# A change to a kernel

A Trainium2 kernel in Tile. Each change is traced through the code before it is run; then its result is given, and at the end why.

## The inputs

From the reference program:

~~~python
D_MODEL = 2048
BATCH = 1
SEQ = 512
DEPTH = 1
PLE_DIM = 256
A_HEADS = 16
A_KV_GROUPS = 4
A_REP = A_HEADS // A_KV_GROUPS
HEAD_DIM = 64
A_WIDTH = A_HEADS * HEAD_DIM
A_KV_WIDTH = A_KV_GROUPS * HEAD_DIM
CMP_LEN = 32
CMP_STRIDE = 16
CMP_RATIO = CMP_LEN // CMP_STRIDE
SEL_BLOCK = 64
SEL_TOP_N = 16
WINDOW = 512
Q_BLOCK = 128
FORCE_BONUS = 1000.0
B_WIDTH = D_MODEL // 2
B_GROUPS = 8
B_GROUP_DIM = B_WIDTH // B_GROUPS
B_CHUNK = 128
N_BRANCHES = 2
NEG = -1e30
EPS = 1e-6
IN_SPLITS = [A_WIDTH,
             6 * A_KV_WIDTH,
             3 * A_HEADS,
             A_WIDTH,
             2 * B_WIDTH,
             B_WIDTH,
             N_BRANCHES * D_MODEL]
IN_WIDTH = int(sum(IN_SPLITS))
SPLIT_IDX = [int(c) for c in np.cumsum(IN_SPLITS)[:-1]]
kernel_name = "hybrid_nsa_gmlp_gated_block"
_drawn_inputs = setup_inputs
def setup_inputs(seed: int = 0) -> dict:
    key = jax.random.key(seed)
    ks = jax.random.split(key, 24)
    f32 = jnp.float32
    nrm = lambda k, shape, sc: jax.random.normal(k, shape, f32) * sc
    L = DEPTH
    return {
        "x": nrm(ks[0], (BATCH, SEQ, D_MODEL), 1.0),
        "p": nrm(ks[1], (DEPTH, BATCH, SEQ, PLE_DIM), 1.0),
        "norm_g": 1.0 + nrm(ks[2], (L, D_MODEL), 0.05),
        "w_in": nrm(ks[3], (L, D_MODEL, IN_WIDTH), D_MODEL ** -0.5),
        "cmp_pe_k": nrm(ks[4], (L, CMP_LEN, HEAD_DIM), 0.1),
        "cmp_w1_k": nrm(ks[5], (L, CMP_LEN, HEAD_DIM, HEAD_DIM), (CMP_LEN * HEAD_DIM) ** -0.5),
        "cmp_w2_k": nrm(ks[6], (L, HEAD_DIM, HEAD_DIM), HEAD_DIM ** -0.5),
        "cmp_pe_v": nrm(ks[7], (L, CMP_LEN, HEAD_DIM), 0.1),
        "cmp_w1_v": nrm(ks[8], (L, CMP_LEN, HEAD_DIM, HEAD_DIM), (CMP_LEN * HEAD_DIM) ** -0.5),
        "cmp_w2_v": nrm(ks[9], (L, HEAD_DIM, HEAD_DIM), HEAD_DIM ** -0.5),
        "ln_v_g": 1.0 + nrm(ks[10], (L, B_WIDTH), 0.05),
        "ln_v_b": nrm(ks[11], (L, B_WIDTH), 0.02),
        "sgu_w": nrm(ks[12], (L, B_GROUPS, B_CHUNK, B_CHUNK), B_CHUNK ** -0.5),
        "sgu_b": 1.0 + nrm(ks[13], (L, B_GROUPS, B_CHUNK), 0.05),
        "w_up_a": nrm(ks[14], (L, A_WIDTH, D_MODEL), A_WIDTH ** -0.5),
        "w_up_b": nrm(ks[15], (L, B_WIDTH, D_MODEL), B_WIDTH ** -0.5),
        "w_out": nrm(ks[16], (L, D_MODEL, D_MODEL), D_MODEL ** -0.5),
        "w_ple": nrm(ks[17], (L, PLE_DIM, D_MODEL), PLE_DIM ** -0.5),
        "w_ple_gate": nrm(ks[18], (L, D_MODEL, D_MODEL), D_MODEL ** -0.5),
        "final_g": 1.0 + nrm(ks[19], (D_MODEL,), 0.05),
    }
def setup_inputs(seed=0):
    import zlib
    import numpy as np
    out = dict(_drawn_inputs(seed))
    spreads = {}
    factors = {'norm_g': 2.693,
     'cmp_pe_k': 8.0,
     'cmp_w1_k': 4.451,
     'cmp_w2_k': 4.421,
     'cmp_pe_v': 21.044,
     'ln_v_g': 8.0,
     'ln_v_b': 33.621,
     'sgu_b': 6.026}
    for name, (base, spread) in spreads.items():
        noise = np.random.default_rng([zlib.crc32(name.encode()), seed]).standard_normal(out[name].shape)
        drawn = base * np.exp(spread * noise) if base else spread * noise
        out[name] = __import__('jax').numpy.asarray(drawn.astype(out[name].dtype))
    for name, factor in factors.items():
        out[name] = (out[name] * factor).astype(out[name].dtype)
    return out
~~~

## The kernel

This version passes the check below. Parts that the changes do not touch are left out, as marked.

~~~python
import math
from collections import deque
from contextlib import ExitStack
from functools import partial
import numpy as np
import concourse.bass as bass
import concourse.tile as tile
from concourse import mybir
from concourse._compat import with_exitstack
from concourse.masks import make_identity
F32 = mybir.dt.float32
F32R = mybir.dt.float32r
# ... lines 13 to 16 left out
PSUM = bass.MemoryType.PSUM
P = 128
S = 512
D = 2048
TT = S // P
# ... lines 22 to 24 left out
HD = 64
# ... lines 26 to 31 left out
class Job:
    def __init__(self, name, kind, w, c0, cols, kt, act, evac, banks=None, tail=0, c2=None, order=("15", "63", "7", "24"), sums=None,
                 bank_of=None, reload=False, wide=None):
        self.name, self.kind, self.w, self.c0, self.cols, self.kt = name, kind, w, c0, cols, kt
        self.act, self.evac, self.banks, self.tail = act, evac, banks, tail
        self.c2 = c0 + cols if kind == "S" and c2 is None else c2
        self.order, self.sums, self.reload = order, sums, reload
# ... lines 39 to 61 left out
def probe(nc, banks, w, f, ident):
    lo, up = slice(0, 64), slice(64, 128)
    rows = (lo, up)
    def full(n):
        for i in range(n):
            nc.tensor.matmul(banks[0], w[:, i, :P], w[:, i + 1], start=True, stop=True)
    def turns(n):
        for i in range(n):
            for b, h in zip((0, 1), rows):
                nc.tensor.transpose(banks[b][:, i * 64:i * 64 + 64], f[h, i * P:i * P + P], ident[h, h])
    def rows_64(n):
        for i in range(n):
            for b, h in zip((0, 1), rows):
                nc.tensor.matmul(banks[b], w[h, i, :P], w[h, i + 1], start=True, stop=True)
# ... lines 76 to 84 left out
def kernel_body(ctx: ExitStack, tc: tile.TileContext, x, p, norm_g, w_in,
# ... lines 86 to 94 left out
    const = ctx.enter_context(tc.tile_pool(name="const", bufs=1))
    stream = ctx.enter_context(tc.tile_pool(name="stream", bufs=3))
    acts = ctx.enter_context(tc.tile_pool(name="acts", bufs=1))
    psum = ctx.enter_context(tc.tile_pool(name="psum", bufs=2, space=PSUM))
    def bank(kind, name):
        return psum.tile([P, 512], F32, tag=kind, name=name)
    ident = const.tile([P, P], F32, name="ident")
    make_identity(nc, ident)
# ... lines 103 to 140 left out
    deferred = []
    def flush():
        todo = list(deferred)
        deferred.clear()
        for f in todo:
            f()
    def high(hi, src, scale=None):
        if scale is None:
            nc.scalar.copy(hi, src)
        else:
            nc.scalar.mul(hi, src, scale)
    def low(hi, lo, src, scale=None):
        if scale is None:
            nc.vector.tensor_tensor(out=lo, in0=src, in1=hi.bitcast(F32), op=ALU.subtract)
        else:
            nc.vector.scalar_tensor_tensor(out=lo, in0=src, scalar=scale, in1=hi.bitcast(F32),
                                           op0=ALU.mult, op1=ALU.subtract)
    def split(hi, lo, src, scale=None, later=False):
        high(hi, src, scale)
        if later:
            deferred.append(lambda: low(hi, lo, src, scale))
        else:
            low(hi, lo, src, scale)
# ... lines 164 to 167 left out
    last_sub, before, spots = [], [], {}
# ... lines 169 to 192 left out
    def add_job(job):
# ... lines 194 to 197 left out
        if job.kind == "S":
            half, c2 = job.kt // 2, job.c2
            ld = {}
            if job.sums:
                for p, j in products(job):
                    c, k = {"1": (job.c0, 0), "2": (job.c0, half), "3": (c2, half)}.get(p, (0, 0))
# ... lines 204 to 208 left out
            if job.reload:
                first = [("b11", 0), ("b12", 0)] + [(t, j) for j in range(1, half // 2) for t in ("b12", "b11")]
                for tag, j in first + [(t, j) for t in ("b22", "b11'", "b21") for j in range(half // 2)]:
                    c, k = (job.c0, c2)[tag[2] == "2"], half * (tag[1] == "2") + 2 * j
# ... lines 213 to 219 left out
            groups = [[(tag, j) for j in range(half // 2) for tag in tags] for tags in
# ... lines 221 to 223 left out
            for group in groups:
                for tag, j in group:
                    c, k = (job.c0, c2)[tag[2] == "2"], half * (tag[1] == "2") + 2 * j
                    ld[tag, j] = add_load(tag if tag[1] == "1" else "raw", weights(job, k, 2, c), 2, job.cols)
            for p, j in products(job):
                if not direct:
                    ld["b21'", j] = ld["b21", j]
                last = {"7": ("b11",), "4": ("b12", "b21'"), "3": ("b22",)}.get(p, ())
                if direct and p == "2":
                    last = ("b21",)
                for tag in last:
# ... lines 235 to 237 left out
        first = 0
        while first < job.kt:
            n = min(job.per_load, job.kt - first)
            li = add_load("raw", weights(job, first, n, job.c0), n, job.cols)
            for k in range(first, first + n, job.per_sub):
                last_sub[li] = len(subs)
                subs.append((job, k, min(job.per_sub, first + n - k), (li, first)))
            first += n
    raw, parts = {}, {}
    state = {"loads": 0, "sum": 0, "high": 0, "low": 0, "ahead": 0, "more": 1, "pops": 2, "due": 0, "b11": 0, "late": 0, "rate": 0, "T": 0, "between": False, "step": None, "slot": None}
    def ring(i, dtype, n=2):
        return quad["ring"].tile([P, n, S], dtype, tag=f"b11{i}", name="b11")
    def load_to(i):
        while state["loads"] <= min(i, len(loads) - 1):
# ... lines 252 to 267 left out
            if tag == "T":
                nc.gpsimd.dma_start(t, wide_weights(jobs[-1], "b11", 4 + state["T"]), accum_op=ALU.add)
                state["T"] += 1
    def load_next():
        while state["loads"] < len(loads):
# ... lines 273 to 276 left out
            if b is not None and last_sub[b] >= state["low"]:
# ... lines 278 to 319 left out
    def split_to(i, more=1, lows=True):
        while state["high"] < len(subs):
            h = state["high"]
# ... lines 323 to 326 left out
            if job.kind == "S" and narrow(job, k):
                hi = [stream.tile([P, job.cols], F32R, tag="hi", name="hi", bufs=4) for _ in range(2)]
                src = source(h)
                for a in range(2):
                    high(hi[a], src[:, a])
                parts[h] = [hi, None, src]
                state["high"] += 1
# ... lines 334 to 341 left out
            high(hi, src)
            parts[h] = [hi, None, src]
            state["high"] += 1
        sum_to(i + 1)
        if not lows:
            return
        while state["low"] <= min(i, state["high"] - 1):
            job, k, n, ld = subs[state["low"]]
            pt = parts[state["low"]]
            if job.kind == "S" and narrow(job, k):
                pt[1] = [stream.tile([P, job.cols], F32R, tag="lo", name="lo") for _ in range(2)]
                for a in range(2):
                    low(pt[0][a], pt[1][a], pt[2][:, a])
                state["low"] += 1
                load_next()
                continue
            if job.kind == "S":
                pt[1] = quad["pool"].tile([P, 2, job.cols], F32R, tag="ls", name="ls", bufs=3)
            elif k >= job.kt - job.tail:
                pt[1] = f_tiles["tail"]("l", k - job.kt + job.tail)
            else:
                pt[1] = stream.tile([P, n, job.cols], F32R, tag="lo", name="lo")
            low(*pt)
            state["low"] += 1
# ... lines 366 to 369 left out
            if job.wide is not None and k == "6":
                nc.gpsimd.dma_start(raw[ld["b12", n]], wide_weights(job, "b21", n), accum_op=ALU.add)
# ... lines 372 to 380 left out
    def slow_one():
# ... lines 382 to 387 left out
    def pop():
        state["late"] += state["rate"]
        while state["late"] >= 1:
            state["late"] -= 1
            slow_one()
# ... lines 393 to 397 left out
    def wide_units(job, si):
        sets = {}
        order = products(job)
        for n, (p, u) in enumerate(order):
            flush()
            split_to(min(si + state["ahead"], len(subs) - 1), lows=False)
# ... lines 404 to 411 left out
            if p in "125" and u < 2:
                sets[b][2 * cb:2 * cb + 2] = [bank(job.banks[b][cb], f"ps_pg{p}{cb}{t}") for t in range(2)]
# ... lines 414 to 428 left out
        side = bank("t", "ps_side")
        for o, t, cols in ((sets[0][2], 0, slice(512)), (side, 1, slice(0, 256)), (sets[0][3], 1, slice(256, 512))):
# ... lines 431 to 440 left out
            if t:
                job.last(o, cols)
# ... lines 443 to 446 left out
    def gemm():
        si = 0
        for job in jobs:
            if job.wide is not None:
                yield from wide_units(job, si)
                continue
            if job.kind == "S":
                sets = {}
                quad["spare"] = {"o": "g", "g": "o", "s": "o", "t": "o"}[job.banks[0]]
                half = job.kt // 2
                for p, j in products(job):
# ... lines 458 to 469 left out
                    if b not in sets:
                        sets[b] = [bank(job.banks[b], f"ps_{job.name}{b}{t}") for t in range(2)]
# ... lines 472 to 490 left out
            if job.kind == "T":
                ps = bank("g", "ps_" + job.name)
            else:
                ps = [bank(b, f"ps_{job.name}{t}") for t, b in enumerate(job.banks)]
# ... lines 495 to 528 left out
            if job.tail:
# ... lines 530 to 532 left out
                for t in range(TT):
                    sl = slice(t * P, t * P + P)
                    for i, (hi, lo, _) in enumerate(wt):
# ... lines 536 to 570 left out
    def parts_later(hi, lo, src, then=None, at=deferred):
        def second():
            low(hi, lo, src)
            if then:
                then()
        def first():
            high(hi, src)
            (lows_behind if at is behind else deferred).append(second)
        at.append(first)
    stores = {"6": [], "3": []}
    third = {}
    def h_chunk(c, temps, homes):
# ... lines 583 to 616 left out
        return [partial(whole, "b", hi_t), partial(whole, "a", lo_t), s1, s2, s3, s4]
# ... lines 618 to 625 left out
    def final_kv(t, c, o, src):
        if o is None:
            if t == 2:
                kv_rows["last"] = quad["pool"].tile([P, 2, S], F32, tag="hs", name="c21", bufs=3)
            o = kv_rows["last"][:, t - 2]
# ... lines 631 to 634 left out
        if t == 3 and not b or b and t == 1:
            later(partial(turn_k, b, t // 2))
        if t == 3:
            later(lambda: deferred.append(partial(turn_k, b, b)))
    def turn_k(b, hf):
        ps = bank("o", "ps_kt")
        for a in range(2):
            for t in range(2):
                nc.tensor.transpose(ps[:, (2 * a + t) * P:(2 * a + t + 1) * P],
                                    kv_rows[b, 2 * hf + t][:, a * P:a * P + P], ident)
        sl, rows = slice(256 * hf, 256 * hf + 256), (slice(0, 64), slice(64, 128))
        for a in range(2):
            for e in range(2):
                nc.scalar.copy(ob_h[rows[e], kk(b, 2 * a + e), sl], ps[rows[e], a * 256:a * 256 + 256])
        def lows():
            for a in range(2):
                for e in range(2):
                    g = kk(b, 2 * a + e)
                    nc.vector.tensor_tensor(out=ob_l[rows[e], g, sl], in0=ps[rows[e], a * 256:a * 256 + 256],
                                            in1=ob_h[rows[e], g, sl].bitcast(F32), op=ALU.subtract)
            if not b and not hf:
                deferred.append(partial(twin_keys, 0))
        deferred.append(lows)
    def twin_keys(b):
        halves = slice(0, 64), slice(64, 128)
        for o in (ob_h, ob_l):
            for e in range(2):
                g = slice(kk(b, e), 8, 4)
                nc.gpsimd.dma_start(o[halves[1 - e], g], o[halves[e], g])
# ... lines 664 to 668 left out
    def evac_gates(ps):
        for t in range(TT):
            nc.scalar.activation(gates[:, t], ps[t][:, 256:304], AF.Tanh, scale=0.5)
        deferred.append(lambda: nc.vector.tensor_scalar(
            out=gates.rearrange("p t c -> p (t c)"), in0=gates.rearrange("p t c -> p (t c)"), scalar1=1.0, scalar2=0.5,
            op0=ALU.add, op1=ALU.mult))
    def turn_vc(a):
        ps = bank("s", "ps_vct")
        for t in range(TT):
            nc.tensor.transpose(ps[:, t * P:t * P + P], vc_rows["t"][:, t, a * P:a * P + P], ident)
        evac_c(1, a)(ps)
    qs, held = {}, []
    def evac_q(ft):
        def f(ps):
            pair = ring((0, 3, 2)[ft % 3], F32R)
            for hh in range(2):
# ... lines 685 to 689 left out
                high(q[a], ps[a], sc)
                (held if state["slot"] in ((2, 3), (4, 3)) else deferred).append(partial(low, q[a], q[b], ps[a], sc))
# ... lines 692 to 696 left out
    def o32_complete(ft, n):
        complete[ft] = complete.get(ft, 0) + n
        if complete[ft] == 2:
            deferred.append(lambda: nc.gpsimd.dma_start(o32_dram[:, ft], o32[:, ft]))
    def evac_za(ft):
        def f(ps):
            halves = [slice(a, a + 256) for a in (256, 0) if (ft, a) in half_done]
            if halves:
# ... lines 705 to 709 left out
            def gate():
                nc.vector.scalar_tensor_tensor(out=t, in0=t, scalar=1.0, in1=ps, op0=ALU.add, op1=ALU.mult)
                for sl in halves:
                    nc.gpsimd.tensor_tensor(out=o32[:, ft, sl], in0=o32[:, ft, sl], in1=t[:, sl], op=ALU.mult)
                if len(halves) == 1:
                    a = 256 - halves[0].start
                    nc.gpsimd.tensor_copy(o32[:, ft, a:a + 256], t[:, a:a + 256])
                    half_done.add((ft, a))
                if halves:
                    o32_complete(ft, len(halves))
            deferred.append(gate)
# ... lines 721 to 724 left out
    def evac_c(which, a):
        def f(ps):
            th, tl = (tok[:, :, which, i] for i in range(2))
            src = ps.rearrange("p (n o e) -> p e o n", n=NCMP, o=8)
            halves = slice(0, 64), slice(64, 128)
            part = [(halves[e], halves[r], 2 * a + r, e) for r in range(2) for e in range(2)]
            for dst, srow, g, e in part:
                nc.scalar.copy(th[dst, :, g, :NCMP], src[srow, e])
            def rest(i):
# ... lines 734 to 736 left out
                if not i:
                    lows_behind.append(partial(rest, 1))
            lows_behind.append(partial(rest, 0))
# ... lines 740 to 784 left out
    def later(f):
        deferred.append(lambda: deferred.append(f))
# ... lines 787 to 799 left out
    def evac_quad(final, place=None, tiles=True, then=None, negate=False):
        keep = {}
        def e(p, ps):
# ... lines 803 to 809 left out
            elif p in "372":
                other, row, c = {"3": ("6", 0, 512), "7": ("5", 2, 512), "2": ("1", 0, 0)}[p]
                for t in range(2):
# ... lines 813 to 823 left out
                    if then and p == "7":
# ... lines 825 to 829 left out
                        deferred.append(rest)
# ... lines 831 to 857 left out
    def u_then(p, o):
# ... lines 859 to 866 left out
        else:
            for i, a in enumerate((act_h, act_l)):
# ... lines 869 to 877 left out
    def final_zb(t, c, o, src):
# ... lines 879 to 883 left out
        deferred.append(rest)
    add_job(Job("u", "S", w_in, C_UV, 512, KT, part_act, evac_quad(final_u, then=u_then), ("s", "g", "t"), order=("1", "2", "5", "63", "7", "4")))
    for i, (n, c, final) in enumerate((("vn", C_UV + 1024, final_vn), ("zb", C_ZB, final_zb))):
# ... lines 887 to 896 left out
    for q, (c, n) in enumerate(((0, 0), (0, 1), (1024, 0), (1024, 1))):
# ... lines 898 to 904 left out
        nc.gpsimd.dma_start(new_part("l", cg, F32), gate_columns(1, cg))
    kept = set()
    def place_up_a(t, c):
        cg = c // 512
        if cg not in kept:
            kept.add(cg)
            new_part("h", cg, F32)
        return parts_of["h"][cg][:, t]
    def gate_a(cg, t):
        o = parts_of["h"][cg][:, t]
        nc.vector.scalar_tensor_tensor(out=o, in0=parts_of["l"][cg][:, t], scalar=1.0, in1=o,
                                       op0=ALU.add, op1=ALU.mult)
    def final_up(i):
        def f(t, c, o, src):
            g, m = (parts_of[n][2 * i + c // 512] for n in "lh")
            nc.vector.scalar_tensor_tensor(out=g[:, t], in0=g[:, t], scalar=1.0, in1=src, op0=ALU.add, op1=ALU.mult)
            if not c:
                f = lambda: add(m[:, t], m[:, t], g[:, t])
                for _ in range(i * (1 + t // 2)):
                    f = partial(deferred.append, f)
                deferred.append(f)
            elif t % 2:
                nc.gpsimd.dma_start(m[:, t - 1:t + 1], g[:, t - 1:t + 1], accum_op=ALU.add)
        return f
    for i in range(2):
        add_job(Job(f"ua{i}", "S", w_up_a, 1024 * i, 512, 8, slot_act(oa_slot), evac_quad(None, lambda t, c, i=i: place_up_a(t, 1024 * i + c), negate=True),
                    (("o", "t", "s"), ("g", "t", "s"))[i]))
    for i in range(2):
        add_job(Job(f"ub{i}", "S", w_up_b, 1024 * i, 512, 8, slot_act(ob_slot), evac_quad(final_up(i), tiles=False),
                    (("o", "t", "s"), ("g", "t", "s"))[i], sums=up_sums[i]))
    x_tiles = {}
    x2_dram = dram.tile([S, D], F32, name="x2_d")
    x2t_dram = dram.tile([P, 2, 4, S], F32R, name="x2t_d")
    s3x_dram = dram.tile([P, 2, 8, 256], F32R, name="s3x_d")
    def add_x(cg, t, src):
        o = x_tiles[cg][t]
        nc.vector.tensor_tensor(out=o, in0=o, in1=src, op=ALU.add if cg in (0, 3) else ALU.subtract)
    def evac_out(p, ps):
        added = {"1": 0, "2": 0, "7": 2, "4": 2, "6": 2}.get(p)
        negated = {"1": 0, "7": 2, "5": 2, "3": 0}.get(p)
        for t in range(2 if negated is not None else 0):
            o = stream.tile([P, 512], F32, tag="hi", name="term", bufs=4)
            nc.scalar.mul(o, ps[t], -1.0)
            nc.gpsimd.dma_start(x2_dram[block(negated + t, 512)], o, accum_op=ALU.add)
# ... lines 949 to 975 left out
    def finish_rows(q):
        top, half = quads[q]
        def of(n, t):
            return wide_rows(n + q)[:, t]
        def tanh():
            for t in range(2):
                nc.scalar.activation(of("sg", t), of("sg", t), AF.Tanh, scale=-0.5 if half else 0.5)
        def squares(t):
            nc.scalar.activation(of("sg", t), of("x", t), AF.Square, scale=D ** -0.5, accum_out=ss[:, 2 * top + t, half:half + 1])
# ... lines 985 to 987 left out
        def times(t):
            nc.vector.scalar_tensor_tensor(out=of("sg", t), in0=of("sg", t), scalar=1.0, in1=of("ple", t), op0=ALU.add, op1=ALU.mult)
            if q == "c":
                nc.gpsimd.dma_start(of("x", t), of("sg", t), accum_op=ALU.add)
        def add_on(t):
            nc.vector.tensor_tensor(out=of("x", t), in0=of("sg", t), in1=of("x", t), op=ALU.add)
            later(partial(squares, t))
        if q == "c":
            squares_c.extend(partial(squares, t) for t in range(2))
            return [tanh, partial(times, 0), partial(times, 1)]
        return [tanh] + [partial(f, t) for t in range(2) for f in (times, add_on)]
    def evac_wide(p, ps, cb):
# ... lines 1000 to 1005 left out
        if p in "137":
# ... lines 1007 to 1009 left out
            if cb:
                background.extend([nothing] * (4 * (q == "a")) + finish_rows(q))
# ... lines 1012 to 1014 left out
    def finish_last(t, ps):
# ... lines 1016 to 1021 left out
        deferred.append(add_on)
# ... lines 1023 to 1031 left out
    def put_row(t, half):
        o, r = wide_rows("x" + "ab"[half])[:, t], rest[:, t:t + 1]
        if half:
# ... lines 1035 to 1037 left out
        nc.sync.dma_start(out[t * P:t * P + P, 1024 * half:1024 * half + 1024], o)
# ... lines 1039 to 1101 left out
    pg.tail, pg.keep, pg.last, pg.tails = end_row, keep_half, last_halves, []
    add_job(pg)
    run = gemm()
    with tc.tile_pool(name="xin", bufs=4, side="right") as xin:
        xt = [xin.tile([P, D], F32, tag="xt", name=f"xt{t}") for t in range(TT)]
# ... lines 1107 to 1112 left out
        g_col = xin.tile([P, KT], F32, name="g_col", bufs=1)
        st = xin.tile([P, TT, 2], F32, name="st", bufs=1)
        order = xin.tile([P, 1], F32, name="order", bufs=1)
        nc.sync.dma_start(p_nat, p.rearrange("(p t) c -> p t c", t=TT))
        nc.gpsimd.dma_start(g_row[:KT], norm_g.rearrange("(k p) -> k p", p=P))
        load_to(2)
        for t in range(TT):
            nc.sync.dma_start(xt[t], x[t * P:t * P + P])
            if t in (1, 2):
                load_to(2 + t)
        spin = bank("o", "ps_spin")
        def keep_busy(n):
            for _ in range(n):
                nc.tensor.matmul(spin[:, :P], ident, ident, start=True, stop=True)
        def stats(t):
            nc.scalar.activation(sq, xt[t], AF.Square, accum_out=st[:, t, 0:1])
            nc.scalar.activation(st[:, t, 1:2], st[:, t, 0:1], AF.Sqrt, bias=eps_t, scale=1.0 / D)
        def scale(t):
            nc.vector.reciprocal(st[:, t, 0:1], st[:, t, 1:2])
            nc.vector.tensor_scalar(out=xt[t], in0=xt[t], scalar1=st[:, t, 0:1], scalar2=None, op0=ALU.mult)
        banks = {}
        def turn(k):
            b = banks[k] = bank("ssggssttoossttoo"[k], "ps_x")
            for t in range(TT):
                nc.tensor.transpose(b[:, t * P:t * P + P], xt[t][:, k * P:k * P + P], ident)
        def turned(k):
            split(act_h(k), act_l(k), banks[k], g_col[:, k:k + 1])
        keep_busy(8)
        state["more"] = 0
        for j in range(2):
            b = bank("t", "ps_p")
            for t in range(TT):
                nc.tensor.transpose(b[:, t * P:t * P + P], p_nat[:, t, j * P:j * P + P], ident)
            src = b.rearrange("p (t q) -> p q t", t=TT)
            h, l = (pl_in[n][:, j].rearrange("p (q t) -> p q t", t=TT) for n in "hl")
            if j == 0:
                for q in (slice(0, 32), slice(32, 64)):
                    nc.vector.tensor_copy(h[:, q], src[:, q])
                split_to(j, 0)
                nc.scalar.copy(h[:, 64:], src[:, 64:])
                low(h, l, src)
            else:
                split(h, l, src)
                split_to(j, 0)
        split_to(3, 0)
        fill(8)
        b = bank("o", "ps_g")
        nc.tensor.transpose(b[:, :P], g_row, ident)
        nc.vector.tensor_copy(g_col, b[:, :KT])
        stats(0)
        scale(0)
        split_to(5, 0)
        stats(1)
        stats(2)
        fill(8)
        scale(1)
        split_to(7, 0)
        scale(2)
        stats(3)
        scale(3)
        nc.gpsimd.tensor_copy(order, st[:, 3, 0:1])
        fill(10)
        split_to(8, 0)
        def turns(ks):
            for k in ks:
                turn(k)
            if ks[0]:
                split_to(8 + ks[0] // 4, 0)
            for k in ks:
                turned(k)
            fill(4)
        fill(2)
        turns(range(4))
        for cg in range(4):
            nc.gpsimd.dma_start(spilled(cg), pl_in["out"][:, cg])
        for k in range(4, KT, 4):
            turns(range(k, k + 4))
        state["more"] = 1
        state["ahead"] = 2
        fill(3)
        split_to(13)
    ph_r = ExitStack()
    quad["ring"] = ph_r.enter_context(tc.tile_pool(name="ring", bufs=1))
    def weight_sum(job, q, p, first, second):
        ks = slice(2 * q, 2 * q + 2)
        o = job.sums[p][:, ks]
        def of(name):
            if name in job.sums:
                return job.sums[name][:, ks]
            return weights(job, ks.start + job.kt // 2 * (name[1] == "2"), 2, job.c2 if name[2] == "2" else job.c0)
        return [lambda: nc.gpsimd.dma_start(o, of(first)),
                lambda: nc.gpsimd.dma_start(o, of(second), accum_op=ALU.add)]
    slow.extend(lambda r=slice(t * P, t * P + P): nc.gpsimd.dma_start(x2_dram[r, 512:1024], x[r, 512:1024]) for t in range(TT))
    summed = [j for j in jobs if j.sums]
    for group in (summed[0:2], summed[2:3], summed[3:4]):
        for p, first, second in (("5", "b12", "b11"), ("7", "b22", "b12"), ("6", "7", "b11"), ("4", "6", "b21")):
            chains = [weight_sum(job, q, p, first, second) for job in group for q in range(job.kt // 4)]
# ... lines 1210 to 1213 left out
    for n in range(2):
        gate_slow.extend(lambda i=i, u=q[2], name=q[n], kw={"accum_op": ALU.add} if n else {}:
                    nc.gpsimd.dma_start(gate_sums[:, i], wide_weights(jobs[-1], name, u), **kw) for i, q in enumerate(gate_parts))
# ... lines 1217 to 1231 left out
    with tc.tile_pool(name="cmp", bufs=1) as cmp:
# ... lines 1233 to 1243 left out
        for n, pe in enumerate((pe_k, pe_v)):
# ... lines 1245 to 1247 left out
        for n, w1 in enumerate((w1_k, w1_v)):
            nc.gpsimd.dma_start(w1r[n], w1.rearrange("l d e -> (l d) e").rearrange("(m p) e -> p m e", p=P))
        for n, w2 in enumerate((w2_k, w2_v)):
# ... lines 1251 to 1266 left out
        b = bank("s", "ps_pe")
        nc.tensor.transpose(b[:, :P], pet.rearrange("l i d -> l (i d)"), ident)
        for n in range(2):
            src = b[:, n * NCMP:(n + 1) * NCMP].rearrange("p (s o e) -> p e o s", s=2, o=8)
            for e, rows in enumerate((slice(0, 64), slice(64, 128))):
                h, l = (tok[rows, :, n, i, 0, NCMP:] for i in range(2))
                high(h, src[rows, e])
                deferred.append(partial(low, h, l, src[rows, e]))
# ... lines 1275 to 1286 left out
        hid = [bank("o", f"ps_hid{n}") for n in range(2)]
        moved_a, moved_b = o32[:, 7, :width], o32[:, 6, :2 * width]
        for n, (rows, other) in enumerate(sides):
            for m in range(8):
# ... lines 1291 to 1295 left out
                if m == 7:
                    nc.tensor.matmul(hid[n][:, :2 * width], wh, both, start=False, stop=True)
                    nc.scalar.copy(moved_b[rows], hid[n][other, :2 * width])
                    nc.scalar.copy(moved_a[rows], hid[n][rows, width:2 * width])
                if m % 4 == 3:
                    fill(1)
        quad["b12"].append(partial(ring, 2, F32))
# ... lines 1303 to 1307 left out
        for n, (rows, _) in enumerate(sides):
            nc.vector.tensor_tensor(out=moved_a[rows], in0=hid[n][rows, :width], in1=moved_a[rows], op=ALU.add)
# ... lines 1310 to 1319 left out
        b = bank("o", "ps_kc")
        nc.tensor.matmul(b[:, :128], w2t[0].rearrange("e i f -> e (i f)"), h[:, :, 0], start=True, stop=True)
        split(kc_h, kc_l, b[:, :128].rearrange("p (g n) -> p g n", g=GROUPS))
        b = bank("o", "ps_vc")
# ... lines 1324 to 1336 left out
    quad["pool"] = ph_x.enter_context(tc.tile_pool(name="quad0", bufs=1))
# ... lines 1338 to 1344 left out
    assert not deferred
# ... lines 1346 to 1350 left out
    att = ph_b.enter_context(tc.tile_pool(name="att", bufs=1))
# ... lines 1352 to 1364 left out
    def scores(s):
# ... lines 1366 to 1370 left out
        for hh in range(2):
            h = 2 * ft + hh
            b = bank("s", "ps_s") if i or not hh else b[:, len(br) * n:]
# ... lines 1374 to 1382 left out
        for hh, o in enumerate(outs):
            h = 2 * ft + hh
            pt = att.tile([P, S], F32, tag="prob", name="prob", bufs=6)
            for j in range(len(br)):
                nc.vector.tensor_tensor_reduce(
                    out=pt[:, j * n:j * n + n], in0=o[:, j], in1=b0[:, 512 - n:], scale=-SLOPE[h], scalar=3.0e38,
                    op0=ALU.add, op1=ALU.min, accum_out=st[:, 0, j, hh:hh + 1])
            pts.append(pt)
# ... lines 1391 to 1410 left out
    def blocks(s):
# ... lines 1412 to 1415 left out
        for j in range(len(br)):
            ks = list(range(i + 1))
            for a in range(0, len(ks), 2):
                res.append([(j, k) for k in ks[a:a + 2]])
        return res
    moved = {}
    def transpose_probs(s, bi):
# ... lines 1423 to 1426 left out
        b = bank("t", "ps_t")
        for e, (j, k) in enumerate(bl):
            for hh in range(2):
                c = j * n + k * P
                nc.tensor.transpose(b[:, (2 * e + hh) * P:(2 * e + hh + 1) * P], pts[hh][:, c:c + P], ident)
# ... lines 1432 to 1436 left out
    def values(s, bi):
# ... lines 1438 to 1441 left out
        if i % 2 == 1 and br[0] == 0 and bi == 0:
            obank[ft, i // 2] = bank("o", "ps_o")
        o = obank[ft, i // 2][:, (i % 2) * 256:(i % 2) * 256 + 256]
        for e, (j, k) in enumerate(bl[bi]):
            w = vt[:, br[j], k, g]
            first = br[j] == 0 and bi == 0 and e == 0
            last = br[j] == 1 and bi == len(bl) - 1 and e == len(bl[bi]) - 1
            nc.tensor.matmul(o, w, hi[:, e * 256:e * 256 + 256], start=first, stop=False)
            nc.tensor.matmul(o, w, lo[:, e * 256:e * 256 + 256], start=False, stop=last)
        if i % 2 == 0 and br[-1] == 1 and bi == len(bl) - 1:
            fold(ft, i // 2)
    def fold(ft, hf):
# ... lines 1454 to 1468 left out
        deferred.append(add)
# ... lines 1470 to 1472 left out
    def cmp_scores(g, a):
# ... lines 1474 to 1477 left out
        t, b, halves = pct_t["b"], bank("s", "ps_c"), (slice(0, 64), slice(64, 128))
        for r in range(2):
            nc.tensor.matmul(b, kcp[:, 32 - 32 * r:160 - 32 * r], qs[4 * g + 2 * a + r], start=r == 0, stop=r == 1)
        nc.scalar.copy(t[halves[a], 0], b[halves[1 - a]])
        if a:
            nc.scalar.copy(t[halves[a], 1], b[halves[a]])
        deferred.append(partial(add, t[halves[a], 0], t[halves[a], 0], t[halves[a], 1] if a else b[halves[a]]))
        if a:
            cmp_parts(g)
    def cmp_parts(g):
        for r in range(4):
            rows, cols = slice(32 * r, 32 * r + 32), slice((r % 2) * HD, (r % 2) * HD + HD)
            h, l = (vcb[rows, j, cols] for j in (0, 1 + r // 2))
            nc.gpsimd.tensor_copy(h, vc[rows, g])
            nc.gpsimd.tensor_tensor(out=l, in0=vc[rows, g], in1=h.bitcast(F32), op=ALU.subtract)
    def cmp_softmax(g):
        b = bank("s", "ps_c")
        for i in range(TT):
            nc.tensor.transpose(b[:, i * P:i * P + P], pct_t["s"][:, i * P:i * P + P], ident)
# ... lines 1497 to 1502 left out
        def shift():
            nc.vector.tensor_tensor(out=c, in0=c, in1=c0.unsqueeze(2).to_broadcast([P, TT, 4, NCMP]), op=ALU.add)
            nc.vector.tensor_reduce(out=st[:, 0], in_=c, axis=AX.X, op=ALU.max)
            nc.vector.tensor_tensor(out=c, in0=c, in1=st[:, 0].unsqueeze(3).to_broadcast([P, TT, 4, NCMP]),
                                    op=ALU.subtract)
            deferred.append(exps)
        deferred.append(shift)
        pct_t["c"] = (c, st)
    def cmp_weigh(g):
        c, st = pct_t["c"]
        nc.vector.tensor_reduce(out=st[:, 0], in_=c, axis=AX.X, op=ALU.add)
        nc.vector.reciprocal(st[:, 0], st[:, 0])
        nc.vector.tensor_tensor(out=st[:, 1], in0=st[:, 0], in1=gates[:, :, 4 * g:4 * g + 4], op=ALU.mult)
        nc.gpsimd.tensor_tensor(out=c, in0=c, in1=st[:, 1].unsqueeze(3).to_broadcast([P, TT, 4, NCMP]), op=ALU.mult)
        nc.gpsimd.tensor_tensor(out=c[:, 0], in0=c[:, 0], in1=cm.unsqueeze(1).to_broadcast([P, 4, NCMP]), op=ALU.mult)
    def cmp_transpose(g):
        c, _ = pct_t["c"]
        b = bank("s", "ps_c")
        for i in range(TT):
            nc.tensor.transpose(b[:, i * P:i * P + P], c[:, i].rearrange("p r n -> p (r n)"), ident)
        t, pt = att.tile([P, S], F32, tag="zt", name="pc"), ring(1, F32R)
        nc.scalar.copy(t, b)
        halves = slice(0, 64), slice(64, 128)
        for a in range(2):
            high(pt[halves[a], a], t[halves[a]])
        deferred.append(lambda: [low(pt[halves[a], a], pt[halves[1 - a], a], t[halves[a]]) for a in range(2)])
        pct_t["p"] = pt
    def cmp_values(ft):
        b = bank("s", "ps_c")
        for n, i in enumerate((0, 1 + ft % 2)):
            nc.tensor.matmul(b, vcb[:, i], pct_t["p"][:, ft % 2], start=n == 0, stop=n == 1)
        t = att.tile([P, S], F32, tag="oc", name="oc")
        nc.scalar.copy(t, b)
        oc_t[ft] = t
    off_pe = (cmp_keys, cmp_weigh, weigh, exponentials)
    cmp_keys(0)
    nc.gpsimd.iota(b0, pattern=[[1, S]], base=-384, channel_multiplier=-1, allow_small_or_imprecise_dtypes=True)
    nc.gpsimd.affine_select(out=b0, in_=b0, pattern=[[-1, S]], compare_op=ALU.is_ge, fill=MASKED,
                            base=384, channel_multiplier=1)
    nc.gpsimd.memset(vcb.bitcast(F32).rearrange("p i e -> p (i e)"), 0.0)
    twin_keys(1)
    for f, u in zip((partial(cmp_scores, a=0), partial(cmp_scores, a=1), cmp_softmax), (3, 1, 4)):
        fill(u)
        flush()
        f(0)
    fill(6)
    n = len(slots)
    credit, per_period = 0.0, (phase_b_units - 19) / (n + 3)
# ... lines 1551 to 1553 left out
    for s in range(n + 3):
# ... lines 1555 to 1568 left out
        more = s < n and ft % 2 == 1 and ft < 7 and j == 5
# ... lines 1570 to 1591 left out
        for at, e in enumerate(events):
# ... lines 1593 to 1611 left out
    quad["pool"] = ph_q.enter_context(tc.tile_pool(name="quad", bufs=1))
# ... lines 1613 to 1632 left out
    def put_steps(w, c, dst, scale, negated=False):
        def put(n, tags, places, sl=slice(0, 512)):
            def f():
# ... lines 1636 to 1641 left out
                high(h[:, :width], w[n][:, sl], scale)
                def rest():
                    low(h[:, :width], l[:, :width], w[n][:, sl], scale)
                    for j, i in enumerate(places):
                        for a, o in enumerate((h, l)):
                            nc.gpsimd.dma_start(dst[:, i, a, c], o[:, 256 * j:256 * j + 256])
                deferred.append(rest)
# ... lines 1649 to 1662 left out
    def oa_chunk(c):
# ... lines 1664 to 1669 left out
        return ([load] + 5 * [nothing] + [put("2", ("g0", "g1"), (5, 6))] + 3 * [nothing]
                + [put("1", ("g0",), (0,), lo_t), sums_13, sums_24, put("1", ("g1",), (2, 4)), nothing, put("2", ("g0",), (3, 1))])
    def nothing():
# ... lines 1673 to 1675 left out
    def merged_sums():
        wholes, thirds = {}, {}
        def halves(c):
            return slice(2 * c, 2 * c + 2), slice(2 * c + 8, 2 * c + 10), wholes[c][:, 1], wholes[c][:, 0]
        def parts(hi, lo, src, scale=None):
            high(hi, src, scale)
            deferred.append(lambda: low(hi, lo, src, scale))
# ... lines 1683 to 1687 left out
        def first(k, b, scale):
            o = wholes[(k - 8) // 2][:, 1, k % 2]
            deferred.append(lambda: nc.vector.scalar_tensor_tensor(out=o, in0=b[:, hi_t], scalar=scale, in1=o,
                                                                   op0=ALU.mult, op1=ALU.subtract))
        def third(c):
            _, _, a21, a11 = halves(c)
            thirds[c] = stream.tile([P, 2, 256], F32, tag="lo", name="third")
            sub(thirds[c], a11, a21)
        def second(c):
            _, _, s1, s2 = halves(c)
            add(s2, s2, s1)
        def fourth(c):
            _, k2, s4, s2 = halves(c)
            sub(s4, s2, act_h(k2, lo_t))
            sub(s4, s4, act_l(k2, lo_t))
        def parts_7(c):
            k1 = halves(c)[0]
            parts(act_h(k1, hi_t), act_l(k1, hi_t), thirds[c])
        def parts_of_sum(p, at, scale=None):
            def f(c):
                k1 = halves(c)[0]
                parts(sum_part(p, k1, lo_t), sum_part(p, k1, hi_t), halves(c)[at], scale)
            return f
        plan = [[] for _ in range(28)]
        for c in range(4):
            for f, piece in ((second, 9 + c),
                             (parts_of_sum("6", 3, -1.0), 10 + c), (parts_of_sum("5", 2), 14 + c), (fourth, 18 + c),
                             (parts_of_sum("3", 2), 20 + c)):
                plan[piece].append(partial(f, c))
        cs = (2, 3, 0, 1)
        sevens = [lambda n=n: [f(cs[n - i]) for i, f in ((1, parts_7), (0, third)) if 0 <= n - i < 4] for n in range(5)]
        return whole, first, sevens, [lambda fs=fs: [f() for f in fs] for fs in plan]
    def s4_chunk(c, new_sum=new_sum):
        k1, k2 = slice(2 * c, 2 * c + 2), slice(2 * c + 8, 2 * c + 10)
        w = {}
        def first():
# ... lines 1724 to 1726 left out
        def second():
# ... lines 1728 to 1730 left out
        return [first, second]
# ... lines 1732 to 1736 left out
    b = bank("o", "ps_b")
    nc.tensor.transpose(b[:, :P], bn, ident)
    nc.vector.tensor_copy(sgu_bt, b[:, :8])
    fill(4)
    for hf in range(2):
        b = bank("o", "ps_w")
        for j in range(4):
            nc.tensor.transpose(b[:, j * P:j * P + P], wn[hf][:, j], ident)
# ... lines 1745 to 1763 left out
    def group(g, both):
# ... lines 1765 to 1769 left out
        def first():
# ... lines 1771 to 1774 left out
            for i, src in enumerate((ln_g, ln_b)):
                nc.gpsimd.dma_start(w["n"][:, i], bass.AP(tensor=src.tensor, offset=src.offset + g * P, ap=[[0, P], [1, P]]))
            grab("u", u_dram, "g0", 1)
        def second():
# ... lines 1779 to 1783 left out
        def normal():
            for t in range(TT):
                nc.scalar.activation(w["v"][:, t], w["v"][:, t], AF.Identity, scale=sd[:, t:t + 1], bias=shift[:, t:t + 1])
        def affine():
            w["p"] = stream.tile([P, 2, P], F32R, tag="hi", name="mix_p", bufs=4)
            nc.scalar.copy(w["p"][:, 0], w["w"])
            for i, op in enumerate((ALU.mult, ALU.add)):
                nc.vector.tensor_tensor(out=w["v"], in0=w["v"], in1=w["n"][:, i].unsqueeze(1).to_broadcast([P, TT, P]), op=op)
            nc.vector.tensor_tensor(out=w["p"][:, 1], in0=w["w"], in1=w["p"][:, 0].bitcast(F32), op=ALU.subtract)
        def spatial():
            b = bank(quad["spare"], "ps_sv")
            for n, (i, v) in enumerate(((0, "h"), (0, "l"), (1, "h"))):
                nc.tensor.matmul(b, w["p"][:, i], w[v].rearrange("p t c -> p (t c)"), start=n == 0, stop=n == 2)
            def gate():
                u, z = (w[n].rearrange("p t c -> p (t c)") for n in "uz")
                nc.vector.scalar_tensor_tensor(out=u, in0=b, scalar=sgu_bt[:, g:g + 1], in1=u, op0=ALU.add, op1=ALU.mult)
                nc.vector.tensor_tensor(out=u, in0=u, in1=z, op=ALU.mult)
            deferred.append(gate)
        def turn():
            b = bank(quad["spare"], "ps_ob")
            for t in range(TT):
                nc.tensor.transpose(b[:, t * P:t * P + P], w["u"][:, t], ident)
            def keep():
                if g < 4:
                    o = both["1"] = stream.tile([P, S], F32, tag="lo", name="ob_f", bufs=3)
                else:
                    o = both["2"] = mix["pool"].tile([P, S], F32, tag="v", name="ob_f", bufs=2)
                nc.scalar.mul(o, b, 0.5)
            deferred.append(keep)
        return [first, slow_one, nothing, slow_one, normal, nothing if g < 4 else slow_one, affine, second,
                slow_one, nothing, spatial, slow_one, nothing, turn]
    def group_pair(c):
        both = {}
        put, sums_13, sums_24 = put_steps(both, c, ob_dram, None, negated=True)
        def sums_put():
            sums_24()
            put("1", ("g0",), (2, 4))()
        return (group(c, both) + group(c + 4, both) + [nothing, put("2", ("g0", "g1"), (5, 6)), nothing, nothing,
                put("1", ("v",), (0,), lo_t), sums_13, sums_put, nothing, put("2", ("g1",), (3, 1)), nothing])
    background.append(aggregate)
    for c in range(4):
        background.extend(group_pair(c))
    state["pops"] = 1.42
    state["rate"] = 0
    for q in range(3):
        finish(f"m{q}")
    fill(4 * 8)
    def load_slot(slot, src, i, t):
        t = t.rearrange("p a s -> p (a s)").rearrange("p (h k s) -> p h k s", h=2, k=4)
        nc.gpsimd.dma_start(t, src[:, i])
        slot["1563724"[i]] = t
    load_oa, load_ob = partial(load_slot, oa_slot, oa_dram), partial(load_slot, ob_slot, ob_dram)
# ... lines 1836 to 1846 left out
    def new_x(dtype=F32):
        t = xp.tile([P, 4, S], dtype, tag="x", name="x")
        return t
    load_oa(6, new_x(F32R))
# ... lines 1851 to 1877 left out
    load_ob(6, new_x(F32R))
# ... lines 1879 to 1882 left out
    def turn_merged(i, banks, fills, each):
        fills = list(fills)
        for cg in (2 * i + 1, 2 * i):
            src, scale = parts_of["h"][cg], -0.5 if cg % 2 else 0.5
            if cg % 2:
                dest = [new_part(q, cg - j) for j, q in enumerate("ll")]
            for j in (0, 2):
                pair = [bank(banks[2 - cg % 2 * 2 + j // 2], "ps_m") for e in range(2)]
                for e, b in enumerate(pair):
                    for t in range(TT):
                        c = (j + e) * P
                        nc.tensor.transpose(b[:, t * P:t * P + P], src[:, t, c:c + P], ident)
# ... lines 1895 to 1903 left out
                for e, b in enumerate(pair):
                    begin = len(deferred)
                    split(act_h(k + e, sl), act_l(k + e, sl), b[:, sl], scale, later=True)
                    begin = begin if e else len(deferred)
                    each(k + e, b, scale)
                    if i and cg % 2:
                        again = deferred[begin:]
                        deferred[begin:] = [partial(deferred.extend, again)]
# ... lines 1912 to 1918 left out
    whole, first, sevens, plan = merged_sums()
# ... lines 1920 to 1932 left out
    def turn_x2(cg, banks, units, each=None):
        for j in (0, 2):
            c = 2 * (cg // 2) + j // 2
            w = whole[cg % 2, c] = ring(2 * (cg in (1, 2)) + j // 2, F32)
            pair = [bank(banks[i], "ps_x2") for i in range(2)]
            for i, b in enumerate(pair):
                for t in range(TT):
                    k = (j + i) * P
                    nc.tensor.transpose(b[:, t * P:t * P + P], x_tiles[cg][t][:, k:k + P], ident)
            for i, b in enumerate(pair):
# ... lines 1943 to 1951 left out
    def third_sum(c):
# ... lines 1953 to 1959 left out
        def store():
            for i, t in enumerate((hi, lo)):
# ... lines 1962 to 1982 left out
    def tasks(f, *cs):
        background.extend(partial(f, c) for c in cs)
    load_x(0, new_x())
    background.extend(plan)
    fill(4)
    turn_merged(1, "oggg", (4, 12, 7, 1), first)
# ... lines 1989 to 1993 left out
    load_x(1, new_x(), x2_dram)
# ... lines 1995 to 1997 left out
    load_x(2, new_x())
# ... lines 1999 to 2016 left out
    def load_rows(q, tag, t):
        top, half = quads[q]
        row_tiles[tag + q] = t
        for i in range(2):
            r, c = slice((2 * top + i) * P, (2 * top + i) * P + P), slice(1024 * half, 1024 * half + 1024)
            nc.gpsimd.dma_start(wide_rows(tag + q)[:, i], (x2_dram if tag == "x" else spill)[r, c])
    def last_quarter():
        store_x2(3)
        def each(j, pair):
            for i, b in enumerate(pair):
# ... lines 2027 to 2035 left out
        for t in tiles:
            spots.setdefault(tag, deque()).extend(t[:, i:i + 2] for i in range(0, t.shape[1], 2))
        load_next()
    def at_unit(n):
        if n == 0:
            open_spot("x", new_x())
        if n == 2:
            homes["2", 1], homes["4", 1] = place("h1", F32R), place("l1", F32R)
            homes["5", 1], homes["6", 1] = place("h2", F32R), place("l2", F32R)
            homes["3", 1], homes["7", 1] = place("h3", F32R), place("l3", F32R)
            last_quarter()
            return 2
        if n == 5:
            open_spot("x", new_s4(1, F32))
            for f in (third_sum, sum_5, sum_6, sum_3):
                tasks(f, 2, 3)
            homes["7", 0] = ob_l[:, 0:4]
            for i in range(2):
                nc.gpsimd.dma_start(home("7", 0)[:, i], s3x_dram[:, i, 0:4])
        if n == 8:
            open_spot("T", place("h0", F32))
        if n == 11:
            load_rows("a", "x", new_x())
            open_spot("T", new_s4(1, F32))
        if n == 14:
            assert not background
            open_spot("a", *(ring(i, F32) for i in range(4)))
            row_tiles["sga"] = place("h1", F32)
        if n == 16:
            load_rows("a", "ple", place("l0", F32))
        if n == 24:
            fg = f_tiles["fg"] = place("h1", F32).rearrange("p a s -> p (a s)")
            nc.gpsimd.dma_start(fg, bass.AP(tensor=final_g.tensor, offset=final_g.offset, ap=[[0, P], [1, D]]))
        if n == 26:
            row_tiles["sgb"] = place("h2", F32)
        if n in (28, 30):
            weigh_rows("a", n // 2 % 2)
        if n == 31:
            load_rows("b", "ple", place("l0", F32))
        if n in (32, 35, 41, 44):
            tail_parts(((n - 30) // 4,))
        if n in (32, 34):
            open_spot("c", ring(2 + n // 34, F32))
        if n == 36:
            load_rows("b", "x", new_s4(0, F32))
        if n == 38:
            open_spot("c", ob_h[:, 4:8].bitcast(F32))
        if n == 41:
            load_rows("c", "x", place("h3", F32))
        if n == 43:
            load_rows("c", "ple", place("l2", F32))
        if n == 45:
            load_rows("d", "x", place("l0", F32))
            row_tiles["sgc"] = place("h2", F32)
        if n == 48:
            load_rows("d", "ple", place("l3", F32))
# ... lines 2092 to 2094 left out
        if n == 51:
            put_row(1, 0)
            background.append(partial(put_row, 1, 1))
# ... lines 2098 to 2103 left out
    background.extend([nothing, partial(weigh_rows, "d", 0, slice(512)), partial(weigh_rows, "d", 1, slice(512)), nothing, squares_c[0], nothing, partial(weigh_rows, "c", 0)])
    finish("pg")
    probe(nc, [bank(b, "ps_z") for b in "ot"], ob_h, f_tiles["fg"], ident)
# ... lines 2107 to 2111 left out
def kernel(**inputs):
    import concourse.bacc as _bacc
    from concourse.bass_utils import run_bass_kernel_spmd as _run
# ... lines 2115 to 2120 left out
    for i, (shape, dtype) in enumerate(_OUTS):
# ... lines 2122 to 2127 left out
~~~

## The check

Each version is built for the chip and then run in the instruction-level simulator with its race detector on. The run must end, and the outputs must be finite and agree with the reference within bounds. A version can fail by a data race, a semaphore race, a deadlock, NaN or inf, wrong values, a read of memory that it has not written, or a refusal by the build. The simulator fills memory that was never written with NaN and refuses most reads of bytes that still belong to an earlier tile. Tile gives a tile its slot at its first write; tiles of one tag take their slots in the order in which the code first writes them, while other ready work may be reordered; a deadlock over slots is found when the kernel is built.

## Change 1, to the kernel above

~~~diff
--- before.py
+++ after.py
@@ -1131,10 +1131,17 @@
             nc.vector.reciprocal(st[:, t, 0:1], st[:, t, 1:2])
             nc.vector.tensor_scalar(out=xt[t], in0=xt[t], scalar1=st[:, t, 0:1], scalar2=None, op0=ALU.mult)
         banks = {}
-        def turn(k):
-            b = banks[k] = bank("ssggssttoossttoo"[k], "ps_x")
-            for t in range(TT):
-                nc.tensor.transpose(b[:, t * P:t * P + P], xt[t][:, k * P:k * P + P], ident)
+        def turn(ks):
+            for k in ks:
+                banks[k] = bank("ssggssttoossttoo"[k], "ps_x")
+            last = []
+            for n, (lower, upper) in enumerate(((0, 1), (2, 3), (1, 0), (3, 2))):
+                for t in range(TT):
+                    for k, r in ((ks[lower], slice(0, 64)), (ks[upper], slice(64, 128))):
+                        i = nc.tensor.transpose(banks[k][:, t * P + r.start:t * P + r.stop], xt[t][r, k * P:k * P + P], ident[r, r])
+                        if n > 1 and not t and not r.start:
+                            tc.add_manual_dep(i.ins, last[n - 2].ins.name, mybir.DependencyInfo(mybir.DependencyClass.Sync, mybir.DependencyReason.DATA), reason="one bank from either half of the rows")
+                last.append(i)
         def turned(k):
             split(act_h(k), act_l(k), banks[k], g_col[:, k:k + 1])
         keep_busy(8)
@@ -1174,8 +1181,7 @@
         fill(10)
         split_to(8, 0)
         def turns(ks):
-            for k in ks:
-                turn(k)
+            turn(ks)
             if ks[0]:
                 split_to(8 + ks[0] // 4, 0)
             for k in ks:
~~~

### Trace

1. The diff in order.
 - Hunk 1: `turn(k)` becomes `turn(ks)`. It makes four `ps_x` tiles by `bank("ssggssttoossttoo"[k], "ps_x")`, then issues four rounds of eight half-height transposes. The input is `xt[t][r, k*P:k*P+P]`, the identity is `ident[r, r]`, and the output is 64 columns at `t*P + r.start`. A manual Sync edge is added at the start of rounds 2 and 3.
 - Hunk 2: `turns` calls `turn(ks)` once. `split_to`, `turned` and `fill(4)` stay.

2. Index cover. Take ks = 0..3.
 - Round 0: k0 rows 0:64 and k1 rows 64:128, for t = 0..3.
 - Round 1: k2 lower and k3 upper.
 - Round 2: k1 lower and k0 upper.
 - Round 3: k3 lower and k2 upper.

 Bank k0 gets columns 0:64, 128:192, 256:320, 384:448 in round 0, and 64:128 up to 448:512 in round 2. That is all 512 columns, once each. Banks k1, k2 and k3 are covered likewise. A middle call, ks = range(8, 12), has k8, k9 on "o" and k10, k11 on "s". The last, range(12, 16), has "t", "t", "o", "o". No column is left unwritten before `turned(k)` reads it.

3. Values. Out is `in.T @ identity`. With K = 64, M = 128, N = 64, output column c takes token row r.start + c. Column t*128 + 64 + c is token t*128 + 64 + c, as in the whole transpose. `ident[64:128, 64:128]` is the diagonal block of `make_identity`, so it is a 64x64 identity. The numbers equal those of the old form.

4. Operand legality. Input and identity both start at partition 0, or both at 64, and the output starts at partition 0. These are row tiles of 64 with a full column width. The Trainium skill, TensorE page, has the tile position follow the operands' start partitions at 0/32/64/96. `probe` already issues the same shape: `transpose(banks[b][:, i*64:i*64+64], f[h, i*P:i*P+P], ident[h, h])`. Input and output are both F32.

5. Written-bits. Could a later half transpose clear an earlier half's sums? A start flag clears bits and not data, and each column is written once with nothing accumulated. Round 2 in bank k0 leaves the round 0 columns intact.

6. Slots. The first writes come in the order k0, k1, k2, k3, the order in which the tiles were made, so each tag keeps its order. Each call holds two tiles per tag, and bufs is 2. In the second call k4 waits for the `high` and `low` readers of k0, and k5 for those of k1. Those readers depend only on first-call transposes. Round 2 writes nothing newly allocated. The manual edges go from rounds 2 and 3 back to rounds 0 and 1, always to an instruction already traced. No cycle forms.

7. Edge arguments. At n = 2 `last` holds two entries and `last[0]` is round 0's final transpose (t = 3, upper, k1). At n = 3 `last[1]` is round 1's final one. The test `not t and not r.start` picks the first instruction of the round. The form is `add_manual_dep(from_inst, to_inst.name, DependencyInfo(...))`, with the dependent instruction first. `mybir` is imported. Class `Sync` is the waiting counterpart of `NoSync`.

8. Row tiles in one bank. Round 0 writes bank k0 from row tile 0, and round 2 writes it from row tile 64. The Trainium skill, PSUM page, says two TensorE writes from different row tiles into one bank x quadrant collide unless software orders them. Within a round the two row tiles use different banks: k0/k1, k2/k3, k1/k0, k3/k2. Adjacent rounds 0-1 and 2-3 share none, and rounds 1-2 use k2, k3 against k1, k0. Only 0-2 and 1-3 meet.

9. Does one edge per round suffice? In traced order, round 2's first transpose (k1, lower) waits for round 0's last. Matmuls start and complete in program order, by the TensorE page, so that completion covers all eight of round 0, k0 lower included. The k0 upper transposes sit behind the waiting instruction in the same queue. The same holds for round 3 against round 1. Traced order is closed.

10. Can the scheduler lift k0 upper ahead of the waiting instruction? No printed edge ties k0 upper to k1 lower. Same-bank queue order ties it only to k0 lower. For call one, eight round 1 transposes lie between `last[0]` and its waiter, so the waiter should be ready and goes first by priority. For call two, k6 and k7 ("t") may be free before k4 and k5 ("s"), so round 1 could run before round 0. The waiter would then stand right behind its producer, and k4 upper might be picked first. Between k4 lower's last write and that pick there would still be at least k5 upper's last write, unless k5's bank is late. This stays open as a possibility. The `fill(4)` units traced before call two probably hold the engine until both "s" banks are free, but their lines are left out.

11. Between calls. Bank k4 reuses k0's slot. Its first writer waits for k0's readers on ScalarE and VectorE, which waited for both row tiles of k0. k5 upper waits likewise for k1's readers. `keep_busy` and `ps_g` on "o" are full-height, and `turns` reaches "o" only in the third call, after a reader or a release.

12. Readers. `high` and `low` on bank k wait for its last TensorE writer. No reader opens the bank between rounds 0 and 2, since `turned` is traced after all four rounds.

13. Weighing. Values, coverage, slots and operands close. The riskiest access is k0 upper into the bank that k0 lower wrote, closed in traced order by the `tc.add_manual_dep` line with in-order completion. What remains is a reordering in later calls that would put k4 upper before the waiter, a PSUM data race. That is possible but not shown by the printed lines. A refusal of the edge call is a smaller risk. The forecast is a pass, with a race as the main alternative.

Verdict before the run: it passes the check (chance of passing: 64 in 100).

### Result

The version failed with a data race.

~~~text
PsumBankConflict: PSUM bank conflict (core 0): PE WRITE(ps_x_364) and the earlier PE WRITE(ps_x_364) both use PSUM bank 7, partitions 0-31, and nothing orders them: the earlier instruction is PE instruction #109 and engine PE is only synchronized with PE instructions through #89. PSUM collision: two Tensor Engine matmuls from different row tiles (stationary operands at SBUF partitions 64 and 0, tiling mode 64x128) write the same PSUM bank quadrant (partitions 0-127 and 0-127) without ordering. The PE array runs different row tiles of one tiling mode concurrently; on trn2 this is NRT error 1004 (PSUM_COLLISION) at 4 or more fp32 columns per matmul and silently wrong sums at 1-2 columns.
Prior Instruction I-374 :  PE Matmult out=[dt.float32@ps_x_364_set+448:[[512, 128], [1, 64]]] in=[dt.float32@ident_69_set+8256:[[128, 64], [1, 64]], dt.float32@xt3_139_set+131200:[[2048, 64], [1, 128]]] start_tensor_calc=True stop_tensor_calc=True is_transpose=True tile_size=(64, 128) tile_position=(64, 0) 
Current Instruction I-383 :  PE Matmult out=[dt.float32@ps_x_364_set:[[512, 128], [1, 64]]] in=[dt.float32@ident_69_set:[[128, 64], [1, 64]], dt.float32@xt0_136_set+128:[[2048, 64], [1, 128]]] start_tensor_calc=True stop_tensor_calc=True is_transpose=True tile_size=(64, 128) tile_position=(0, 0) 
~~~

## Trying a fix

Both instructions write `ps_x_364`, the tile of k = 1. I-374 takes `xt3` at 131200 = 64*2048 + 128 and writes columns 448 on: the last upper transpose of round 0, PE #109, held in `last[0]`. I-383 takes `xt0` at 128: the first lower transpose of round 2, which gets the `tc.add_manual_dep` edge to exactly I-374. PE is nevertheless synchronized only through #89. So the edge produced no wait inside the one queue, and rounds 2 and 3 of the change put a second row tile into banks of rounds 0 and 1. A repair can keep each bank to one row tile. A pair k, k + 1 fills one bank from rows 0:64 and the other from 64:128, 256 columns for each k, and `turned` reads both. No other printed place mixes row tiles so.

~~~diff
--- before.py
+++ after.py
@@ -1135,14 +1135,15 @@
             for k in ks:
                 banks[k] = bank("ssggssttoossttoo"[k], "ps_x")
-            last = []
-            for n, (lower, upper) in enumerate(((0, 1), (2, 3), (1, 0), (3, 2))):
+            for k in ks:
                 for t in range(TT):
-                    for k, r in ((ks[lower], slice(0, 64)), (ks[upper], slice(64, 128))):
-                        i = nc.tensor.transpose(banks[k][:, t * P + r.start:t * P + r.stop], xt[t][r, k * P:k * P + P], ident[r, r])
-                        if n > 1 and not t and not r.start:
-                            tc.add_manual_dep(i.ins, last[n - 2].ins.name, mybir.DependencyInfo(mybir.DependencyClass.Sync, mybir.DependencyReason.DATA), reason="one bank from either half of the rows")
-                last.append(i)
+                    c = k % 2 * 256 + t * 64
+                    for h, r in enumerate((slice(0, 64), slice(64, 128))):
+                        nc.tensor.transpose(banks[k - k % 2 + h][:, c:c + 64], xt[t][r, k * P:k * P + P], ident[r, r])
         def turned(k):
-            split(act_h(k), act_l(k), banks[k], g_col[:, k:k + 1])
+            c = k % 2 * 256
+            for h in range(2):
+                hi, lo = (f(k).rearrange("p (t h r) -> p h t r", t=TT, h=2)[:, h] for f in (act_h, act_l))
+                src = banks[k - k % 2 + h][:, c:c + 256].rearrange("p (t r) -> p t r", t=TT)
+                split(hi, lo, src, g_col[:, k:k + 1])
         keep_busy(8)
         state["more"] = 0
~~~

Each `ps_x` bank now has one row tile, so no TensorE wait is needed within it. A reused slot still waits for its readers. Each pair has one tag and first writes keep their order, so bank counts stay at two per tag. Column t*128 + h*64 + r is read back from the right bank. The new risk is the strided view of `act_h(k)`, whose lines are left out; it is likely two-dimensional. A pass is expected. Chance of passing: 85 in 100.

The patched version passed the check.

The pass confirms that the half-height transposes hold when each `ps_x` bank takes one row tile; the patched version was not run on a chip. This cures the fault without a manual edge. It gives up one bank per k: `turned` now makes two half-width splits for each k. The strided views rest on the left-out lines of `act_h` and `act_l`, and the build and the values bear them out.

## Why change 1 failed

The deciding rule is the Trainium skill's, PSUM page: writes from different row tiles to one bank and quadrant need software ordering. Tile gives two TensorE instructions on one bank queue order only. Before the change every transpose in `turn` was full height, so no `ps_x` bank met two row tiles.

On a chip, that page confirms the hazard for overlapping writes. Whether these overlap is unclear: eight round 1 transposes to other banks stand between.

The trace in hindsight. Step 7 went wrong: "Class `Sync` is the waiting counterpart of `NoSync`." It inferred a hardware wait from a name. Step 9 built on it and declared "Traced order is closed", and step 13 repeated that. The conflict lay in traced order, in the first call.

Before the run, the code showed that `i` and `last[n - 2]` are both `nc.tensor.transpose`, with `r` switching row tiles, and no printed line waits on a semaphore. That was enough to leave the edge unproved.

Step 10 looked for the race in a reordering of later calls; none was needed. Step 8 named the hazard correctly. The `probe` precedent in step 4 shows operand shape only: its two halves write separate banks, as they do in the patched version.

To carry over. When a change writes one quadrant of a PSUM bank from two TensorE row tiles of one tiling mode, check that an actual completion wait or an explicit drain separates them, or that each row tile has its own PSUM tile; a manual dependency between two instructions on that engine is not evidence of a wait.
